# Transformer encoder block: two attention branches, layer norms, expert-choice mixture of experts

A Trainium2 kernel in Tile, and a series of changes to it. Each change is traced through the code, then its result is given.

The kernel first projects 1024 tokens, a 16 by 64 grid, into queries, keys, values and gates: `proj` accumulates 24 matmuls per 128 features and 512 tokens from high and low float32r parts. Generator units in `queue` are advanced by `fill` between the attention steps, 16 windowed (`wg_steps`, branch b) and 16 neighbourhood (`na_steps`, branch a). Branch a keeps its tokens in column order, at position `c * 16 + r`, while branch b and the gates keep row order. The branch outputs and gates pass through the DRAM tiles `ya_d`, `yb_d` and `g_d`; `branch` multiplies them by their weights and gates, and the output projection, norm, router and experts follow. Semaphores between engines and DMAs come from tracked accesses to each tile, slots come from tagged pools, and TensorE's order is the order of the code.

## The inputs

The reference program's inputs, by name, type and shape:

~~~text
x: float32 [1, 1024, 1024]
w_in: float32 [1, 1024, 4352]
b_in: float32 [1, 4352]
rpb: float32 [1, 8, 15, 31]
sink: float32 [1, 8]
w_branch_a: float32 [1, 512, 1024]
w_branch_b: float32 [1, 512, 1024]
w_out: float32 [1, 1024, 1024]
ln1_g: float32 [1, 1024]
ln1_b: float32 [1, 1024]
w_router: float32 [1, 1024, 16]
w_gate: float32 [1, 16, 1024, 2048]
w_up: float32 [1, 16, 1024, 2048]
w_down: float32 [1, 16, 2048, 1024]
ln2_g: float32 [1, 1024]
ln2_b: float32 [1, 1024]
~~~

## The kernel

This version passes the check below. Parts that the changes do not touch are left out, as marked.

~~~python
from contextlib import ExitStack
import concourse.bass as bass
import concourse.tile as tile
from concourse import mybir
from concourse._compat import with_exitstack
from concourse.masks import make_identity
F32 = mybir.dt.float32
F32R = mybir.dt.float32r
I32 = mybir.dt.int32
U32 = mybir.dt.uint32
AF = mybir.ActivationFunctionType
ALU = mybir.AluOpType
PSUM = bass.MemoryType.PSUM
DRAM = bass.MemoryType.DRAM
P = 128
S = 1024
D = 1024
KD = D // P
HD = 64
GRID = 64
E = 16
CAP = 128
DFF = 2048
ALPHA = 2.0 ** 0.25
EPS = 1e-5
NEG = -1e30
BIG = -3.0e38
FILL = 5
FILA = 7
RB = 31 * 16
LH, LL = 3, 2
RAW = 13
BG = 2
N1 = 5
TX = (0, 1, 2, 4, 5)
UJ = 3
EXTRA = {7: (("hh", 1), ("yt", 1)), 9: (("hsh", 1), ("hsl", 1)), 10: (("xsh", 2), ("xsl", 2))}
WAIT = (7, 9, 10)
NA = 5
ZB = 2
SEQ = [0, 0, 0, 0, 0, 1, 0, 1, 1]
# ... lines 42 to 44 left out
MAN = {mybir.EngineType.Pool, mybir.EngineType.DVE}
TP = (0, 1, 2, 3, 4, 5)
N2 = 3
AH = (0, 2, 2, 1, 2, 2, 0, 0)
@with_exitstack
def encoder_block(ctx, tc, x, w_in, b_in, rpb, sink, w_branch_a, w_branch_b, w_out, ln1_g, ln1_b,
# ... lines 51 to 59 left out
    drm = ctx.enter_context(tc.tile_pool(name="drm", bufs=1, space=DRAM))
    ya_d = drm.tile([512, S], F32, name="ya_d")
    yb_d = drm.tile([512, S], F32, name="yb_d")
    g_d = drm.tile([2 * D, S], F32, name="g_d")
    rp_d = drm.tile([2, 8, 16, 8, RB], F32, name="rp_d")
    h_d = drm.tile([S, D], F32, name="h_d")
    acc_d = drm.tile([S, D], F32, name="acc_d")
    cst = ctx.enter_context(tc.tile_pool(name="cst", bufs=1))
    stat = ctx.enter_context(tc.tile_pool(name="stat", bufs=4))
    def f32(ap):
        return ap.bitcast(F32)
    ident = cst.tile([P, P], F32, name="ident")
    make_identity(nc, ident)
    p1 = ctx.enter_context(ExitStack())
    wp = p1.enter_context(tc.tile_pool(name="wp", bufs=2, side="right"))
    def wchunk(src, shape):
        raw = wp.tile(shape, F32, name="wraw", tag="wraw", bufs=3)
        nc.sync.dma_start(raw, src)
        hi = wp.tile(shape, F32R, name="whi", tag="whi")
        nc.scalar.activation(hi, raw, AF.Copy)
        lo = wp.tile(shape, F32R, name="wlo", tag="wlo")
        nc.vector.tensor_tensor(lo, raw, f32(hi), op=ALU.subtract)
        return hi, lo
    def w_in_raw(c):
        raw = wp.tile([P, KD, P], F32, name="wraw", tag="wraw", bufs=3)
        nc.sync.dma_start(raw, win[:, c * P:(c + 1) * P].rearrange("(k p) e -> p k e", p=P))
        return raw
    def w_in_split(raw):
        hi = wp.tile([P, KD, P], F32R, name="whi", tag="whi")
        nc.scalar.activation(hi, raw, AF.Copy)
        lo = wp.tile([P, KD, P], F32R, name="wlo", tag="wlo")
        nc.vector.tensor_tensor(lo, raw, f32(hi), op=ALU.subtract)
        return hi, lo
    att = p1.enter_context(ExitStack())
    pp = att.enter_context(tc.tile_pool(name="pp", bufs=2, space=PSUM))
    acp = att.enter_context(tc.tile_pool(name="acp", bufs=1))
    xp = att.enter_context(tc.tile_pool(name="xp", bufs=1))
    tbp = att.enter_context(tc.tile_pool(name="tbp", bufs=2))
    qkv = att.enter_context(tc.tile_pool(name="qkv", bufs=1))
    vtp = att.enter_context(tc.tile_pool(name="vtp", bufs=1))
    spp = att.enter_context(tc.tile_pool(name="spp", bufs=2))
    prp = att.enter_context(tc.tile_pool(name="prp", bufs=2))
    evp = att.enter_context(tc.tile_pool(name="evp", bufs=3))
    psc = att.enter_context(tc.tile_pool(name="psc", bufs=1, space=PSUM))
    ptp = att.enter_context(tc.tile_pool(name="ptp", bufs=3, space=PSUM))
    pvp = att.enter_context(tc.tile_pool(name="pvp", bufs=1, space=PSUM))
    ctx.enter_context(tc.manual_schedule(engines={mybir.EngineType.PE}))
    xT = {}
    for h in range(2):
        for part in ("hi", "lo"):
            xT[part, h] = xp.tile([P, KD, 512], F32R, name="xT" + part + str(h))
    def x_load(t):
        xt = qkv.tile([P, D], F32, name="xt", tag="k", bufs=6)
        nc.sync.dma_start(xt, x2[t * P:(t + 1) * P, :])
        return xt
    def x_tile(xt, t):
        for h in range(2):
            pt = ptp.tile([P, 4, P], F32, name="pt")
            for j in range(4):
                nc.tensor.transpose(pt[:, j, :], xt[:, (4 * h + j) * P:(4 * h + j + 1) * P], ident)
            sl = slice((t % 4) * P, (t % 4 + 1) * P)
            dst = xT["hi", t // 4][:, 4 * h:4 * h + 4, sl]
            nc.scalar.activation(dst, pt, AF.Copy)
            nc.vector.tensor_tensor(xT["lo", t // 4][:, 4 * h:4 * h + 4, sl], pt, f32(dst), op=ALU.subtract)
    held = {}
    wq, raws = [], []
    def load_raw(n):
        while len(raws) < n and wq:
            c = wq.pop(0)
            raws.append((c, w_in_raw(c)))
    def fetch():
        load_raw(1)
        if raws:
            c, raw = raws.pop(0)
            held["w", c] = w_in_split(raw)
        load_raw(1)
    order = [16, 17, 12, 13]
    brow = evp.tile([34, P], F32, name="brow", tag="e")
# ... lines 138 to 148 left out
    bps = ptp.tile([P, 4, P], F32, name="pt")
    nc.tensor.transpose(bps[:, 0, :34], brow, ident[:34, :34])
    bcol = acp.tile([P, 34], F32, name="bcol")
    nc.vector.tensor_copy(bcol, bps[:, 0, :34])
    def proj(c, nh):
        hi, lo = held["w", c]
        ps = pp.tile([P, 512], F32, name="pj")
        n = 0
        for a, part in ((hi, "hi"), (hi, "lo"), (lo, "hi")):
            for k in range(KD):
                nc.tensor.matmul(ps, a[:, k, :], xT[part, nh][:, k, :], start=(n == 0), stop=(n == 3 * KD - 1))
                n += 1
                yield ps
    def na_table(h):
        t = tbp.tile([P, 896], F32, name="nat", tag="tb")
        for kind, c0, o, w in ((0, 7, 0, 384), (1, 15, 384, 256), (1, 7, 640, 256)):
            base = rp_d[kind, 0, 0, h]
            src = bass.AP(tensor=base.tensor, offset=base.offset + c0 * 16,
                          ap=[[P * RB - 16, 8], [8 * RB, 16], [1, w]])
            nc.gpsimd.dma_start(t[:, o:o + w], src)
        return t
    def by_column(ap, nh):
        return ap.rearrange("p (c r) -> p r c", r=16)[:, 8 * nh:8 * nh + 8, :]
    def by_row(ap):
        return ap.rearrange("p (r c) -> p r c", c=GRID)
    def kside(ps, c, half, khh, kll, view, src_view):
        lo, hi = half * HD, (half + 1) * HD
        src, b = src_view(ps[lo:hi]), bcol[lo:hi, c:c + 1]
        for o in (half, 1 - half):
            nc.scalar.activation(view(khh[o * HD:(o + 1) * HD]), src, AF.Identity, bias=b)
        for o in range(2):
            nc.vector.scalar_tensor_tensor(view(kll[o * HD:(o + 1) * HD]), src, b, f32(view(khh[lo:hi])),
                                           op0=ALU.add, op1=ALU.subtract)
    def qside(src, c, half, qs, view):
        lo, hi = half * HD, (half + 1) * HD
        o = 1 - half
        b = bcol[lo:hi, c:c + 1]
        nc.scalar.activation(view(qs[lo:hi]), src, AF.Identity, bias=b)
        nc.vector.scalar_tensor_tensor(view(qs[o * HD:(o + 1) * HD]), src, b, f32(view(qs[lo:hi])),
                                       op0=ALU.add, op1=ALU.subtract)
    def k_unit(key, c, nh):
        if nh == 0:
            held[key] = ([qkv.tile([P, S], F32R, name="khh", tag="k", bufs=6) for _ in range(2)],
                         [qkv.tile([P, S], F32R, name="kll", tag="k", bufs=6) for _ in range(2)])
        for ps in proj(c, nh):
            yield
        for half in range(2):
            if key == "kB":
                v, sv = lambda ap: ap[:, nh * 512:(nh + 1) * 512], lambda ap: ap
            else:
                v, sv = lambda ap: by_column(ap, nh), by_row
            kside(ps, c, half, held[key][0][half], held[key][1][half], v, sv)
        done.add((key, nh))
    def q_unit(key, c, nh):
        for ps in proj(c, nh):
            yield
        for half in range(2):
            qs = qkv.tile([P, 512], F32R, name="qs", tag="q", bufs=8)
            held.setdefault(key, {})[half, nh] = qs
            qside(ps[half * HD:(half + 1) * HD], c, half, qs, lambda ap: ap)
        done.add((key, nh))
    def qa_unit(key, c, nh):
        if nh == 0:
            held[key] = {(half, g): qkv.tile([P, 512], F32R, name="qs", tag="q", bufs=8)
                         for half in range(2) for g in range(2)}
        for ps in proj(c, nh):
            yield
        for half in range(2):
            for g in range(2):
                src = by_row(ps[half * HD:(half + 1) * HD])[:, :, 32 * g:32 * g + 32]
                qside(src, c, half, held[key][half, g], lambda ap: by_column(ap, nh))
        done.add((key, nh))
    def v_split(key, vt, j0, last):
        pt = ptp.tile([P, 4, P], F32, name="pt")
        for j in range(4):
            nc.tensor.transpose(pt[:, j, :], vt[:, (j0 + j) * P:(j0 + j + 1) * P], ident)
        v = qkv.tile([P, 4, 2, P], F32R, name="vs", tag="v", bufs=4)
        p4 = pt.rearrange("p t (h d) -> p t h d", h=2)
        nc.scalar.activation(v[:, :, :, :HD], p4, AF.Copy)
        nc.vector.tensor_tensor(v[:, :, :, HD:], p4, f32(v[:, :, :, :HD]), op=ALU.subtract)
        held.setdefault(key, []).append(v)
        done.update(last)
    def v_unit(key, c, nh):
        for ps in proj(c, nh):
            yield
        vt = evp.tile([P, 512], F32, name="vt", tag="e")
        nc.scalar.activation(vt, ps, AF.Identity, bias=bcol[:, c:c + 1])
        later.append([8, lambda: v_split(key, vt, 0, [(key, nh)])])
    def va_unit(key, c, nh):
        if nh == 0:
            held["vt", key] = vtp.tile([P, S], F32, name="vta")
        vt = held["vt", key]
        for ps in proj(c, nh):
            yield
        nc.scalar.activation(by_column(vt, nh), by_row(ps), AF.Identity, bias=bcol[:, c:c + 1])
        if nh:
            later.append([8, lambda: v_split(key, vt, 0, [(key, 0)])])
            later.append([14, lambda: v_split(key, vt, 4, [(key, 1)])])
    def g_unit(c, nh):
        for ps in proj(c, nh):
            yield
        gt = evp.tile([P, 512], F32, name="gt", tag="e")
        nc.scalar.activation(gt, ps, AF.Identity, bias=bcol[:, c:c + 1])
        nc.sync.dma_start(g_d[(c - 18) * P:(c - 17) * P, nh * 512:(nh + 1) * 512], gt)
    queue, later, cur, done = [], [], [None], set()
    def fill(n):
# ... lines 255 to 273 left out
        if not queue and cur[0] is None:
            while later:
                later.pop(0)[1]()
    def units(f, *a):
        return [(f, a + (nh,)) for nh in range(2)]
    def qkv_units(i):
        return units(qa_unit, ("q", i), i) + units(k_unit, ("k", i), 4 + i) + units(va_unit, ("v", i), 8 + i)
    gates = [u for d in range(8) for c in (18 + d, 26 + d) for u in units(g_unit, c)]
    def wg_steps(kv, n):
        kBh, kBl = held["kB"]
# ... lines 284 to 287 left out
        W = nk * P
        o = {}
        def scores(g0):
            if g0 == 0:
                o["mx"] = stat.tile([P, 4], F32, name="mx")
                o["st"] = stat.tile([P, 4, 4], F32, name="st")
                o["s"] = spp.tile([P, 4, 384], F32, name="sB", tag="s")
            ps = psc.tile([P, 2, 512], F32, name="sc")
            for g in (g0, g0 + 1):
                q = held["qB", kv, g // 2][g % 2, n // 4][:, (n % 4) * P:(n % 4 + 1) * P]
                for i, kk in enumerate((kBh[kv], kBl[kv])):
                    nc.tensor.matmul(ps[:, g - g0, :W], q, kk[:, kb0 * P:(kb1 + 1) * P], start=(i == 0), stop=(i == 1))
            for g in (g0, g0 + 1):
                nc.vector.tensor_tensor_reduce(out=o["s"][:, g, :W], in0=ps[:, g - g0, :W],
                                               in1=wgt[kv][:, g, off:off + W], scale=0.125, scalar=BIG,
                                               op0=ALU.add, op1=ALU.max, accum_out=o["mx"][:, g:g + 1])
        def soft():
# ... lines 305 to 307 left out
            nc.vector.tensor_scalar(st[:, 0], mx, -1.0, None, op0=ALU.mult)
            nc.vector.tensor_tensor(st[:, 1], sk, mx, op=ALU.subtract)
            nc.scalar.activation(st[:, 1], st[:, 1], AF.Exp)
            for g in range(4):
# ... lines 312 to 315 left out
            for g in range(4):
                nc.gpsimd.tensor_scalar(sS[:, g, :W], sS[:, g, :W], st[:, 3, g:g + 1], 1.0,
                                        op0=ALU.mult, op1=ALU.mult)
        def turn(b):
            if b == 0:
                o["pT"] = prp.tile([P, 3, 2, 512], F32R, name="pTB", tag="pt")
            if b >= nk:
                return
            pT = o["pT"]
            pt = ptp.tile([P, 4, P], F32, name="pt")
            for g in range(4):
                nc.tensor.transpose(pt[:, g, :], o["s"][:, g, b * P:(b + 1) * P], ident)
            ptf = pt.rearrange("p g q -> p (g q)")
            nc.scalar.activation(pT[:, b, 0, :], ptf, AF.Copy)
            nc.vector.tensor_tensor(pT[:, b, 1, :], ptf, f32(pT[:, b, 0, :]), op=ALU.subtract)
        def out_():
            pT = o["pT"]
            po = pvp.tile([P, 512], F32, name="po")
            for b in range(nk):
                kb = kb0 + b
                for i in range(2):
                    nc.tensor.matmul(po, vB[kb // 4][:, kb % 4, kv, :], pT[:, b, i, :],
                                     start=(b == 0 and i == 0), stop=(b == nk - 1 and i == 1))
            p2 = po.rearrange("p (a r q) -> p a r q", r=2, q=P)
            y = evp.tile([P, 2, P], F32, name="yB", tag="e")
            for half in range(2):
                tmp = evp.tile([P, 2, P], F32, name="ytmp", tag="e")
                u, q = half * HD, (1 - half) * HD
                nc.scalar.activation(tmp[u:u + HD], p2[q:q + HD, :, half, :], AF.Copy)
                nc.vector.tensor_tensor(y[u:u + HD], p2[u:u + HD, :, half, :], tmp[u:u + HD], op=ALU.add)
            nc.scalar.dma_start(
# ... lines 347 to 349 left out
    def na_steps(i, half, quad):
# ... lines 351 to 360 left out
        def scores(g0):
            if g0 == 0:
                o["mx"] = stat.tile([P, 4], F32, name="mx")
                o["st"] = stat.tile([P, 4, 4], F32, name="st")
                o["s"] = spp.tile([P, 4, 384], F32, name="sA", tag="s")
            ps = psc.tile([P, 2, 512], F32, name="sc")
# ... lines 367 to 372 left out
            for g in (g0, g0 + 1):
                b = 4 * quad + g
                t0, W = (384, 256) if b == 0 else (640, 256) if b == 7 else (0, 384)
                nc.vector.tensor_tensor_reduce(out=o["s"][:, g, :W], in0=ps[:, g - g0, :W], in1=tab[:, t0:t0 + W],
                                               scale=0.125, scalar=BIG, op0=ALU.add, op1=ALU.max,
                                               accum_out=o["mx"][:, g:g + 1])
        def soft():
            mx, st, sS = o["mx"], o["st"], o["s"]
            nc.vector.tensor_scalar(st[:, 0], mx, -1.0, None, op0=ALU.mult)
            W = [(span[b][1] - span[b][0] + 1) * P for b in span]
            for g in range(4):
                nc.scalar.activation(sS[:, g, :W[g]], sS[:, g, :W[g]], AF.Exp, bias=st[:, 0, g:g + 1],
                                     accum_out=st[:, 2, g:g + 1])
            nc.vector.reciprocal(st[:, 3], st[:, 2])
            for g in range(4):
                nc.gpsimd.tensor_scalar(sS[:, g, :W[g]], sS[:, g, :W[g]], st[:, 3, g:g + 1], 1.0,
                                        op0=ALU.mult, op1=ALU.mult)
        def turn(n):
            if n == 0:
                o["pT"] = prp.tile([P, 2, 11 * P], F32R, name="pTA", tag="pt")
            kt, g0, m, at = use[n]
            pT = o["pT"]
            pt = ptp.tile([P, 4, P], F32, name="pt")
# ... lines 396 to 399 left out
            hi = pT[:, 0, at:at + m * P]
            nc.scalar.activation(hi, ptf, AF.Copy)
            nc.vector.tensor_tensor(pT[:, 1, at:at + m * P], ptf, f32(hi), op=ALU.subtract)
        def out_():
            pT = o["pT"]
            po = pvp.tile([P, 512], F32, name="po")
            for w, (kt, g0, m, at) in enumerate(use):
                for u in range(2):
                    nc.tensor.matmul(po[:, g0 * P:(g0 + m) * P], vA[kt // 4][:, kt % 4, half, :],
                                     pT[:, u, at:at + m * P], start=(w == 0 and u == 0),
                                     stop=(w == len(use) - 1 and u == 1), skip_group_check=True)
            c, q = half * HD, (1 - half) * HD
            tmp = evp.tile([P, 512], F32, name="ytmp", tag="e")
            y = evp.tile([P, 512], F32, name="yA", tag="e")
            nc.scalar.activation(tmp[c:c + HD], po[q:q + HD], AF.Copy)
            nc.vector.tensor_tensor(y[c:c + HD], po[c:c + HD], tmp[c:c + HD], op=ALU.add)
            nc.scalar.dma_start(ya_d[i * P + c:i * P + c + HD, quad * 512:(quad + 1) * 512], y[c:c + HD])
        return ([lambda: scores(0), lambda: (scores(2), soft())], [lambda n=n: turn(n) for n in range(5)], out_)
    queue += units(k_unit, "kB", 16) + units(v_unit, "vB", 17) + units(q_unit, ("qB", 0, 0), 12) \
        + units(q_unit, ("qB", 0, 1), 13)
    cur[0] = queue[0][0](*queue.pop(0)[1])
    for t in range(4, 8):
# ... lines 422 to 424 left out
    sinkb = acp.tile([P, 8], F32, name="sinkb")
    nc.scalar.dma_start(sinkb, bass.AP(tensor=sink.tensor, offset=sink.offset, ap=[[0, P], [1, 8]]))
    dist = evp.tile([P, 384], F32, name="dist", tag="e")
    nc.gpsimd.iota(dist, pattern=[[1, 384]], base=-P, channel_multiplier=-1,
                   allow_small_or_imprecise_dtypes=True)
    nc.vector.scalar_tensor_tensor(dist, dist, -1.0, dist, op0=ALU.mult, op1=ALU.max)
    far = evp.tile([P, 384], F32, name="far", tag="e")
    nc.vector.tensor_scalar(far, dist, float(P), 8.0 * NEG, op0=ALU.is_gt, op1=ALU.mult)
    wgt = []
    for kv in range(2):
        t = tbp.tile([P, 4, 384], F32, name="wgt", tag="tb")
# ... lines 436 to 439 left out
    rp = prp.tile([P, 3, RB], F32, name="rp", tag="pt")
    nc.gpsimd.memset(rp[:, 0, :], NEG)
    for r in range(16):
        r0 = min(max(r - 4, 0), 8)
        nc.gpsimd.dma_start(rp[r * 8:(r + 1) * 8, 0, r0 * 31:(r0 + 8) * 31],
                            bass.AP(tensor=rpb.tensor, offset=rpb.offset + (r0 - r + 7) * 31,
                                    ap=[[15 * 31, 8], [1, 8 * 31]]))
    wide = rp[:, 2, :].rearrange("p (c r) -> p c r", r=16)
    nc.vector.tensor_scalar(wide, rp[:, 0, :].rearrange("p (r c) -> p c r", c=31), 8.0, None, op0=ALU.mult)
    nc.gpsimd.memset(rp[:, 1, :], 8.0 * NEG)
    nc.gpsimd.tensor_copy(rp[:, 1, 7 * 16:23 * 16], rp[:, 2, 7 * 16:23 * 16])
    for kind in range(2):
        nc.gpsimd.dma_start(rp_d[kind].rearrange("c r h x -> (r h) c x"),
                            rp[:, 1 + kind:2 + kind, :].to_broadcast([P, 8, RB]))
    g0 = iter(gates)
    def G(n):
        return [next(g0) for _ in range(n)]
    q1 = [(q_unit, (("qB", 1, c), 14 + c, nh)) for nh in range(2) for c in range(2)]
    na0 = qkv_units(0)
    queue += G(6) + q1 + na0[2:] + G(2) + na0[:2] + G(2)
# ... lines 460 to 462 left out
    queue += list(g0)
    wq.extend([a[1] if f is not g_unit else a[0] for f, a in queue if a[-1] == 0 and a[-2] not in (17, 12, 13)])
    fill(24 * 6)
    steps = [("w", kv, n) for kv in range(2) for n in range(8)]
    steps += [("n", i, half, quad) for i in range(4) for half in range(2) for quad in range(2)]
    prev = prev2 = None
    for x in range(len(steps) + 2):
        st = None
        if x < len(steps):
# ... lines 472 to 477 left out
            if k[0] == "w":
                while any((("qB", k[1], c), k[2] // 4) not in done for c in range(2)):
                    fill(1)
                st = wg_steps(*k[1:])
            else:
                while any(((m, k[1]), nh) not in done for m in "qkv" for nh in range(2)):
                    fill(1)
                st = na_steps(*k[1:])
        seq, heads, turns = [], list(st[0]) if st else [], list(prev[1]) if prev else []
        while heads or turns:
            seq += [heads.pop(0)] if heads else []
            seq += [turns.pop(0)] if turns else []
        for f in seq + ([prev2[2]] if prev2 else []):
            f()
            fill(2 * FILL if x <= 1 else FILA if x < len(steps) and steps[x][0] == "n" else FILL)
        prev2, prev = prev, st
    fill(10 ** 6)
    att.close()
    rt = ctx.enter_context(tc.tile_pool(name="rt", bufs=1, reuse_waits="tile"))
    rawb = ctx.enter_context(tc.tile_pool(name="rawb", bufs=1, reuse_waits="tile"))
    mid = ctx.enter_context(ExitStack())
    mxp = mid.enter_context(tc.tile_pool(name="mxp", bufs=1, reuse_waits="tile"))
    yhp = mid.enter_context(tc.tile_pool(name="yhp", bufs=1, reuse_waits="tile"))
    br = mid.enter_context(ExitStack())
    gp = br.enter_context(tc.tile_pool(name="gp", bufs=5, reuse_waits="tile"))
    wos = p1.enter_context(tc.tile_pool(name="wos", bufs=4, side="right", reuse_waits="tile"))
    zp = br.enter_context(tc.tile_pool(name="zp", bufs=6, space=PSUM, reuse_waits="tile"))
    mix = []
    for i, part in enumerate(("h", "l")):
        big = [rawb.tile([P, 2048], F32R, name="mixa" + part, tag="raw" + str(NA + 2 * i + u)) for u in range(2)]
        mix.append([[big[d // 4][:, (d % 4) * 512:(d % 4 + 1) * 512] for d in range(8)],
                    [mxp.tile([P, 512], F32R, name="mixb" + part + str(d)) for d in range(8)]])
    yT = {}
    for nm, src in (("b", yb_d), ("a", ya_d)):
        yT[nm] = [[yhp.tile([P, S], F32R, name="y" + part, tag="y" + nm + part + str(k)) for k in range(4)]
                  for part in ("h", "l")]
    def y_load(nm, src):
        for k in range(4):
            raw = gp.tile([P, S], F32, name="yraw", tag="g")
            nc.sync.dma_start(raw, src[k * P:(k + 1) * P, :])
            s0, hi, lo = raw, yT[nm][0][k], yT[nm][1][k]
            if nm == "a":
                s0, hi, lo = raw.rearrange("p (c r) -> p r c", r=16), by_row(hi), by_row(lo)
            nc.scalar.activation(hi, s0, AF.Copy)
            nc.vector.tensor_tensor(lo, s0, f32(hi), op=ALU.subtract)
    y_load("b", yb_d)
    wbr = {}
    def w_load(nm, src, d):
        wbr[nm] = wchunk(src[:, d * P:(d + 2) * P].rearrange("(k p) e -> p k e", p=P), [P, 4, 2 * P])
    sg = {}
    def gate(nm, d):
        o, src = (8, wb2) if nm == "b" else (0, wa2)
        if d % 2 == 0:
            w_load(nm, src, d)
        sg[nm, d] = gp.tile([P, S], F32, name="sg", tag="g")
        nc.sync.dma_start(sg[nm, d], g_d[(o + d) * P:(o + d + 1) * P, :])
        nc.scalar.activation(sg[nm, d], sg[nm, d], AF.Sigmoid)
    def branch(nm, d):
        cs = slice((d % 2) * P, (d % 2 + 1) * P)
        g = sg[nm, d]
        for nh in range(2):
            sl = slice(nh * 512, (nh + 1) * 512)
            hi, lo = wbr[nm]
            z = zp.tile([P, 512], F32, name="z")
            n = 0
            for a, u in ((hi, 0), (lo, 0), (hi, 1)):
                for k in range(4):
                    nc.tensor.matmul(z, a[:, k, cs], yT[nm][u][k][:, sl], start=(n == 0), stop=(n == 11))
                    n += 1
            nc.vector.tensor_tensor(g[:, sl], g[:, sl], z, op=ALU.mult)
            if nm == "a":
                nc.gpsimd.tensor_tensor(g[:, sl], g[:, sl], sg["b", d][:, sl], op=ALU.add)
                nc.scalar.activation(mix[0][nh][d], g[:, sl], AF.Copy)
                nc.vector.tensor_tensor(mix[1][nh][d], g[:, sl], f32(mix[0][nh][d]), op=ALU.subtract)
    wor = {}
    def wo_load(pool, k):
        wor[k] = pool.tile([P, D], F32, name="wraw", tag="wraw", bufs=3 if pool is wp else 4)
        nc.sync.dma_start(wor[k], wo2[k * P:(k + 1) * P, :])
    def wo_split(k):
        nm = "b" if k < 4 else "a"
        hi, lo = (yhp.tile([P, D], F32R, name="wo" + part, tag="y" + nm + part + str(k % 4)) for part in ("h", "l"))
        nc.scalar.activation(hi, wor[k], AF.Copy)
        nc.vector.tensor_tensor(lo, wor[k], f32(hi), op=ALU.subtract)
        return hi, lo
    gate("b", 0)
    y_load("a", ya_d)
    for d in range(0, 8, 2):
        work = [(nm, d + u) for u in range(2) for nm in ("b", "a")]
        if d == 4:
            for k in range(4):
                wo_load(wos, k)
        if d == 6:
            work = [(nm, d + u) for nm in ("b", "a") for u in range(2)]
        for nm, u in work:
            if (nm, u) not in sg:
                gate(nm, u)
        if d == 6:
            for k in range(4, 7):
# ... lines 576 to 584 left out
    lnc = mid.enter_context(tc.tile_pool(name="lnc", bufs=1, reuse_waits="tile"))
    lnp = mid.enter_context(tc.tile_pool(name="lnp", bufs=2, reuse_waits="tile"))
    lps = mid.enter_context(tc.tile_pool(name="lps", bufs=2, space=PSUM, reuse_waits="tile"))
    rawa = ctx.enter_context(tc.tile_pool(name="rawa", bufs=1, side="right", reuse_waits="tile"))
    count = [0, 0, 0, 0]
    def rawslot():
        i = count[0] % RAW
        count[0] += 1
        pool = rawa if i < NA else rawb if i < NA + 4 else pools[0]
        return pool.tile([P, 2048], F32, name="raw", tag="raw" + str(i))
    HALF = slice(0, 1024), slice(1024, 2048)
    def load(src, parts=1):
        raw = rawslot()
        r, w = raw.rearrange("p (a b) -> p a b", a=src.shape[1]), src.shape[1] // parts
        for j in range(0, src.shape[1], w):
            nc.sync.dma_start(r[:, j:j + w], src[:, j:j + w])
        return [(raw, slice(0, 2048))] if parts == 1 else [(raw[:, sl], sl) for sl in HALF]
    def load_into(i, after):
        raws = [mtp.tile([P, KD, P], F32, name=n + "raw", tag=n, bufs=b).rearrange("p k d -> p (k d)") for n, b in EXTRA[i]]
        for j, raw in enumerate(raws):
            if after is not None:
                nc.vector.tensor_copy(raw[:, :1], after)
            nc.sync.dma_start(raw, first[i][:, j])
        ahead[i] = list(zip(raws, HALF))
    def gu_src(src, e, f, c):
        return src[0, e, c * 512:(c + 1) * 512, f * 1024:(f + 1) * 1024].rearrange("(k p) f -> p k f", p=P)
    pools = []
    ahead = {}
    def brow_of(pool, v, name):
        t = pool.tile([P, D], F32, name=name)
        nc.scalar.dma_start(t, bass.AP(tensor=v.tensor, offset=v.offset, ap=[[0, P], [1, D]]))
        return t
    g1 = brow_of(lnc, ln1_g, "g1")
    b1 = brow_of(lnc, ln1_b, "b1")
    mhalf = rt.tile([P, 1], F32, name="mhalf")
    nc.gpsimd.memset(mhalf, -0.5)
    wrt = rt.tile([P, KD, E], F32, name="wrt")
    nc.scalar.dma_start(wrt, wr2.rearrange("(k p) e -> p k e", p=P))
    aff = rt.tile([P, 8, E], F32, name="aff")
    srt = [lnc.tile([r, P], F32, name="srt" + str(i)) for i, r in enumerate((80, 80, 48, 48, E, E, 48))]
    for i in (0, 2):
        nc.gpsimd.memset(srt[i], 0.0)
    thr = rt.tile([E, 1], F32, name="thr")
    def norm_stats(z, stt):
        for h in range(2):
            nc.vector.bn_stats(stt[:, 6 * h:6 * h + 6], z[:, h * 512:(h + 1) * 512])
        norm_rest(stt)
    def norm_rest(stt):
        nc.vector.bn_aggr(stt[:, 12:14], stt[:, :12].rearrange("p (c k) -> p c k", k=6))
        nc.vector.tensor_scalar(stt[:, 14:15], stt[:, 13:14], EPS, None, op0=ALU.add)
        nc.gpsimd.tensor_tensor(stt[:, 15:16], stt[:, 14:15], mhalf, op=ALU.pow)
    def norm(z, stt, g, b, o, eng):
        norm_stats(z, stt)
        nc.vector.tensor_scalar(z, z, stt[:, 12:13], stt[:, 15:16], op0=ALU.subtract, op1=ALU.mult)
        nc.vector.tensor_tensor(z, z, g, op=ALU.mult)
        eng.tensor_tensor(o, z, b, op=ALU.add)
    def bitonic(a, b, n, d):
        while d:
            x, y = (v[:n].rearrange("p (n u d) -> p n u d", u=2, d=d) for v in (a, b))
            nc.vector.tensor_tensor(y[:, :, 0, :], x[:, :, 0, :], x[:, :, 1, :], op=ALU.max)
            nc.vector.tensor_tensor(y[:, :, 1, :], x[:, :, 0, :], x[:, :, 1, :], op=ALU.min)
            a, b, d = b, a, d // 2
            yield
        return a
    def sort(x, y, n):
        for r in range(8):
            for h in range(2):
                c, o = x[:n, 64 * h:64 * h + 64], y[:n, 64 * h + 8 * r:64 * h + 8 * r + 8]
                nc.vector.max(o, c)
                if r < 7:
                    nc.vector.match_replace(c, o, c, -2.0)
            yield
        for h, op in ((0, ALU.max), (1, ALU.min)):
            nc.vector.scalar_tensor_tensor(x[:n, 64 * h:64 * h + 64], y[:n, 64:], -1.0, y[:n, :64], op0=ALU.mult, op1=op)
        yield
        return (yield from bitonic(x, y, n, 32))
    def put(dst, q, p, sign):
        for h in range(2):
            sl = slice(64 * h, 64 * h + 64)
            nc.vector.tensor_scalar(dst[q:q + E, sl], p[:, sl], sign * (1.0 - 2.0 * h), None, op0=ALU.mult)
    def merge(n):
        b = srt[5] if held["top"] is srt[4] else srt[4]
        nc.vector.scalar_tensor_tensor(b, n, -1.0, held["top"][:E], op0=ALU.mult, op1=ALU.max)
        held["top"] = yield from bitonic(b, srt[9 - srt.index(b)], E, 64)
# ... lines 669 to 691 left out
    def out_tile(t):
        ts = slice(t * P, (t + 1) * P)
        m = slice((t % 4) * P, (t % 4 + 1) * P)
        xr = lnp.tile([P, D], F32, name="xr")
        nc.sync.dma_start(xr, x2[ts, :])
        z = lnp.tile([P, D], F32, name="z1", bufs=ZB)
        po = [lps.tile([P, 512], F32, name="po1", tag="po1", bufs=4) for _ in range(2)]
        stt = stat.tile([P, 16], F32, name="ln")
# ... lines 700 to 722 left out
        def store():
            nc.scalar.activation(xr, z, AF.Copy, scale=ALPHA)
            nc.scalar.dma_start(h_d[ts, :], z)
            nc.scalar.dma_start(acc_d[ts, :], xr)
# ... lines 727 to 730 left out
    def route_tile(t, h1):
        hT = [lnp.tile([P, 4, P], F32, name="hT" + str(h), bufs=1) for h in range(2)]
        for h in range(2):
            pt = lps.tile([P, 4, P], F32, name="pt1", tag="pt1", bufs=3)
# ... lines 735 to 741 left out
        pl = lps.tile([P, 512], F32, name="pl", tag="pl", bufs=1)
        for k in range(KD):
            nc.tensor.matmul(pl[:, :E], hT[k // 4][:, k % 4, :], wrt[:, k, :], start=(k == 0), stop=(k == KD - 1))
        sm = stat.tile([P, 4], F32, name="sm")
        ex = stat.tile([P, E], F32, name="ex")
# ... lines 747 to 751 left out
        p3 = lps.tile([P, 4, P], F32, name="pt1", tag="pt1", bufs=3)
# ... lines 753 to 758 left out
    def background(n):
        while bg and n:
            if next(bg[0], 0) == 0:
                bg.pop(0)
            n -= 1
# ... lines 764 to 778 left out
    def warm(n):
        wm = lps.tile([P, 4, P], F32, name="pt1", tag="pt1", bufs=3)
        for i in range(n):
            nc.tensor.matmul(wm[:, 0, :], ident, ident, start=(i == 0), stop=(i == n - 1))
# ... lines 783 to 792 left out
    mps = moe.enter_context(tc.tile_pool(name="mps", bufs=2, space=PSUM, reuse_waits="tile"))
    BF16 = mybir.dt.bfloat16
    iot = rt.tile([P, P], F32, name="iot")
    nc.gpsimd.iota(iot, pattern=[[1, P]], base=0, channel_multiplier=-1, allow_small_or_imprecise_dtypes=True)
    tri = rt.tile([P, P], BF16, name="tri")
    nc.vector.tensor_scalar(tri, iot, 0.0, None, op0=ALU.is_gt)
    oneb = rt.tile([P, P], BF16, name="oneb")
    nc.gpsimd.memset(oneb, 1.0)
    out_ = rt.tile([P, 8, E], F32, name="outs")
    onef = out_[:E].rearrange("p t e -> p (t e)")
    nc.gpsimd.memset(onef, 1.0)
    slots = rt.tile([P, P], BF16, name="slots")
    nc.gpsimd.iota(slots, pattern=[[1, P]], base=0, channel_multiplier=0, allow_small_or_imprecise_dtypes=True)
    rhs = rt.tile([P, 8, E, 5], BF16, name="rhs")
    for t in range(8):
        nc.gpsimd.memset(rhs[:, t, :, 1], float(t * P))
    pid = rt.tile([P, 1], F32, name="pid")
    nc.gpsimd.iota(pid, pattern=[[0, 1]], base=0, channel_multiplier=1, allow_small_or_imprecise_dtypes=True)
    nc.vector.tensor_copy(rhs[:, :, :, 0], pid[:, :, None].to_broadcast([P, 8, E]))
    dg = rt.tile([E, E], F32, name="dg")
    nc.vector.tensor_scalar(dg, ident[:E, :E], thr, None, op0=ALU.mult)
    pb = mps.tile([P, 512], F32, name="gu", tag="gu", bufs=4)[:, None, :]
    nc.tensor.matmul(pb[:, 0, :E], onef, dg, start=True, stop=True)
    cmp = rt.tile([P, 8, 2, E], BF16, name="cmp")
    prod = rt.tile([P, 8, 2, E], F32, name="prod")
    slot = rt.tile([P, 8, E], F32, name="slot")
    tmp = iot.rearrange("p (t e) -> p t e", t=8)
    def rank(e0, e1):
# ... lines 821 to 825 left out
        pc = mps.tile([P, 4, P], F32, name="mt").rearrange("p a b -> p (a b)")[:, :16 * n]
# ... lines 827 to 842 left out
    row = rt.tile([P, 1], F32, name="row")
    picks = {}
    def choose(e):
        match(e)
        pick(e)
        return fetch_rows(e)
    def match(e):
        oh = rtp.tile([P, 8, P], BF16, name="oh", bufs=1)
        nc.vector.tensor_tensor(oh, slots[:, None, :].to_broadcast([P, 8, P]),
                                slot[:, :, e:e + 1].to_broadcast([P, 8, P]), op=ALU.is_equal)
        picks["oh", e] = oh
    def pick(e):
        oh = picks["oh", e]
        pg = picks["pg", e] = mps.tile([P, 4, P], F32, name="mt")
        for t in range(8):
            nc.tensor.matmul(pg[:, 0, :5], oh[:, t, :], rhs[:, t, e, :], start=(t == 0), stop=(t == 7))
    def fetch_rows(e):
        pg = picks["pg", e]
        g = rtp.tile([P, 8], F32, name="gsl", bufs=4)
        idx = rtp.tile([P, 1], I32, name="idx", bufs=4)
# ... lines 863 to 869 left out
        xg = mtp.tile([P, D], F32, name="xg", tag="xg")
# ... lines 871 to 873 left out
    rawp = moe.enter_context(tc.tile_pool(name="rawp", bufs=1, reuse_waits="tile"))
    hlp = moe.enter_context(tc.tile_pool(name="hlp", bufs=1, reuse_waits="tile"))
    mtp = moe.enter_context(tc.tile_pool(name="mtp", bufs=1, reuse_waits="tile"))
    rtp = moe.enter_context(tc.tile_pool(name="rtp", bufs=2, reuse_waits="tile"))
# ... lines 878 to 884 left out
    def halves(src, parts=1):
        n = src.shape[1] // 2
        return [(src[:, n * h:n * (h + 1)], parts) for h in range(2)]
    def down_src(s, c):
        r0 = (s % 2) * 1024 + c * 512
        return w_down[0, s // 2, r0:r0 + 512, :].rearrange("(k p) d -> p k d", p=P)
# ... lines 891 to 906 left out
    def split_hi(u):
        raws = ahead.pop(u, None) or load(*plan[u])
        hi = hlp.tile([P, 2048], F32R, name="mhi", tag="hi", bufs=LH + 1)
        for src, sl in raws:
            nc.scalar.activation(hi[:, sl], src, AF.Copy)
        part[u] = [raws, hi]
        count[1] += 1
    def split_lo(u):
        raws, hi = part[u]
        lo = hlp.tile([P, 2048], F32R, name="mlo", tag="lo", bufs=LL + 1)
        for src, sl in raws:
            nc.vector.tensor_tensor(lo[:, sl], src, f32(hi[:, sl]), op=ALU.subtract)
        part[u] = [(hi[:, sl], lo[:, sl]) for sl in HALF]
        count[2] += 1
    def unit():
        u = count[3]
        while count[1] < min(u + LH + 1, len(plan)):
            split_hi(count[1])
        while count[2] < min(u + LL + 1, len(plan)):
            split_lo(count[2])
        count[3] += 1
        return part.pop(u)
    def split_half(src, hi, lo, h):
        pt = mps.tile([P, 4, P], F32, name="mt")
        for j in range(4):
            nc.tensor.transpose(pt[:, j, :], src[:, (4 * h + j) * P:(4 * h + j + 1) * P], ident)
        hs = hi[:, 4 * h:4 * h + 4, :]
        nc.scalar.activation(hs, pt, AF.Copy)
        nc.vector.tensor_tensor(lo[:, 4 * h:4 * h + 4, :], pt, f32(hs), op=ALU.subtract)
    def pair(name, bufs):
        return [mtp.tile([P, KD, P], F32R, name=name + u, tag=name + u, bufs=bufs) for u in ("h", "l")]
    def split_T(src, name, bufs):
        p = pair(name, bufs)
        for h in range(2):
            split_half(src, *p, h)
        return p
    def gemm(banks, st, w, k0, first, last):
        for j, (hi, lo) in enumerate(w):
            k = k0 + j
            for b in range(2):
                sl = slice(b * 512, (b + 1) * 512)
                for n, (a, ww) in enumerate(((st[0], hi), (st[0], lo), (st[1], hi))):
                    nc.tensor.matmul(banks[b], a[:, k, :], ww[:, sl], start=(first and j == 0 and n == 0),
                                     stop=(last and j == len(w) - 1 and n == 2))
    def gemm_cols(bank, st, w, j0):
        for j, (hi, lo) in enumerate(w, j0):
            for u in range(2):
                k, sl = 2 * j + u, slice(u * 512, (u + 1) * 512)
                for n, (a, ww) in enumerate(((st[0], hi), (st[0], lo), (st[1], hi))):
                    nc.tensor.matmul(bank, a[:, k, :], ww[:, sl], start=(k == 0 and n == 0), stop=(k == 7 and n == 2))
    st8 = {}
    def down(s):
        e, f = divmod(s, 2)
        if f == 0:
            st8["y", e] = [mps.tile([P, 512], F32, name="yb", tag="yb") for _ in range(2)]
# ... lines 962 to 967 left out
        if f == 1:
# ... lines 969 to 976 left out
            yt = mtp.tile([P, D], F32, name="yt", tag="yt")
# ... lines 978 to 990 left out
    def experts(s):
        e, f = divmod(s, 2)
        more = f == 0 and e + 1 < E
        if s < 2 * E:
            gb = [mps.tile([P, 512], F32, name="gu", tag="gu", bufs=4) for _ in range(2)]
# ... lines 996 to 1014 left out
        if s == 2 * E - 1:
            place = st8["place"] = mtp.tile([P, 8, P], F32R, name="place", tag="xg")
            for t in range(8):
                nc.vector.tensor_scalar(place[:, t, :], slots, float(t * P), row, op0=ALU.add, op1=ALU.is_equal)
        ub = [mps.tile([P, 512], F32, name="gu", tag="gu", bufs=4) for _ in range(2)]
        hh = mtp.tile([P, 1024], F32, name="hh", tag="hh")
        def silu():
            for b in range(2):
                nc.scalar.activation(hh[:, b * 512:(b + 1) * 512], gb[b], AF.Silu)
        def act(b):
            sl = slice(b * 512, (b + 1) * 512)
            nc.vector.tensor_tensor(hh[:, sl], hh[:, sl], ub[b], op=ALU.mult)
# ... lines 1027 to 1050 left out
    def acc_load(u):
        a = load(acc_d[u * 2 * P:(u + 1) * 2 * P, :].rearrange("(k p) d -> p k d", p=P), 2)
        accs.extend(r for r, _ in a)
# ... lines 1054 to 1060 left out
    def bank(t):
        if t % 4 < 2:
            return mps.tile([P, 512], F32, name="gu", tag="gu", bufs=4)
        if t % 4 == 2:
            return mps.tile([P, 4, P], F32, name="mt").rearrange("p a b -> p (a b)")
        return mps.tile([P, 512], F32, name="yb", tag="yb")
    halves = [slice(h * 512, (h + 1) * 512) for h in range(2)]
    stts = {}
    def total(t):
        z = [bank(t) for _ in range(2)]
        for h, sl in enumerate(halves):
            nc.tensor.matmul(z[h], ident, accs[t][:, sl], start=True, stop=False)
        for h, sl in enumerate(halves):
            for i in range(2):
                nc.tensor.matmul(z[h], place[:, t, :], st8["y"][i][:, sl], start=False, stop=(i == 1))
        return z
    def stats(t):
        z, stt = total(t), stat.tile([P, 16], F32, name="ln")
# ... lines 1079 to 1105 left out
_INS = ['x', 'w_in', 'b_in', 'rpb', 'sink', 'w_branch_a', 'w_branch_b', 'w_out', 'ln1_g', 'ln1_b',
        'w_router', 'w_gate', 'w_up', 'w_down', 'ln2_g', 'ln2_b']
_OUTS = [((1, 1024, 1024), 'float32')]
def kernel(**inputs):
# ... lines 1110 to 1116 left out
    for name in _INS:
        a = _np.ascontiguousarray(inputs[name])
        arrays[f"in_{name}_dram"] = a
        args.append(nc.dram_tensor(f"in_{name}_dram", a.shape, _mybir.dt.from_np(a.dtype), kind="ExternalInput").ap())
    for i, (shape, dtype) in enumerate(_OUTS):
        dt = _mybir.dt.from_np(_np.dtype(dtype))
        args.append(nc.dram_tensor(f"out_{i}_dram", shape, dt, kind="ExternalOutput").ap())
# ... lines 1124 to 1129 left out
~~~

## The check

Each version is built for the chip and then run in the instruction-level simulator with its race detector on. The run must end, and the outputs must be finite and agree with the reference within bounds. A version can fail by a data race (a PSUM bank conflict among them), a semaphore race, a deadlock, NaN or inf, wrong values, a read of memory that it has not written, or a refusal by the build. The simulator fills memory that was never written with NaN and refuses most reads of bytes that still belong to an earlier tile. Tile gives a tile its slot at its first write; tiles of one tag take their slots in the order in which the code first writes them, while other ready work may be reordered; a deadlock over slots is found when the kernel is built.

## Change 1, to the kernel above

~~~diff
--- before.py
+++ after.py
@@ -61,7 +61,7 @@
     ya_d = drm.tile([512, S], F32, name="ya_d")
     yb_d = drm.tile([512, S], F32, name="yb_d")
     g_d = drm.tile([2 * D, S], F32, name="g_d")
-    rp_d = drm.tile([2, 8, 16, 8, RB], F32, name="rp_d")
+    rp_d = drm.tile([2, 16, 8, RB], F32, name="rp_d")
     h_d = drm.tile([S, D], F32, name="h_d")
     acc_d = drm.tile([S, D], F32, name="acc_d")
     cst = ctx.enter_context(tc.tile_pool(name="cst", bufs=1))
@@ -162,10 +162,10 @@
     def na_table(h):
         t = tbp.tile([P, 896], F32, name="nat", tag="tb")
         for kind, c0, o, w in ((0, 7, 0, 384), (1, 15, 384, 256), (1, 7, 640, 256)):
-            base = rp_d[kind, 0, 0, h]
-            src = bass.AP(tensor=base.tensor, offset=base.offset + c0 * 16,
-                          ap=[[P * RB - 16, 8], [8 * RB, 16], [1, w]])
-            nc.gpsimd.dma_start(t[:, o:o + w], src)
+            base = rp_d[kind, 0, h]
+            for c in range(8):
+                src = bass.AP(tensor=base.tensor, offset=base.offset + (c0 - c) * 16, ap=[[8 * RB, 16], [1, w]])
+                nc.gpsimd.dma_start(t[c * 16:(c + 1) * 16, o:o + w], src)
         return t
     def by_column(ap, nh):
         return ap.rearrange("p (c r) -> p r c", r=16)[:, 8 * nh:8 * nh + 8, :]
@@ -449,8 +449,7 @@
     nc.gpsimd.memset(rp[:, 1, :], 8.0 * NEG)
     nc.gpsimd.tensor_copy(rp[:, 1, 7 * 16:23 * 16], rp[:, 2, 7 * 16:23 * 16])
     for kind in range(2):
-        nc.gpsimd.dma_start(rp_d[kind].rearrange("c r h x -> (r h) c x"),
-                            rp[:, 1 + kind:2 + kind, :].to_broadcast([P, 8, RB]))
+        nc.gpsimd.dma_start(rp_d[kind].rearrange("r h x -> (r h) x"), rp[:, 1 + kind, :])
     g0 = iter(gates)
     def G(n):
         return [next(g0) for _ in range(n)]
~~~

The change drops the eight-fold copy axis from `rp_d`, stores each kind once, and makes `na_table` fill each `nat` span with eight 16-partition DMAs in place of one. Two things are to be checked: whether the offset `(c0 - c) * 16` gives every partition group the elements that copy `c` supplied, and whether every hand-built read of `rp_d` is ordered after the DMA that stores that kind.

In the old `rp_d` consecutive copies lie `P * RB` elements apart, so the step `P * RB - 16` takes group `c` to copy `c` at element `(c0 - c) * 16`, and `8 * RB` walks 16 grid rows at head `h`. The new pattern starts at `base.offset + (c0 - c) * 16`, keeps `[8 * RB, 16]` and `[1, w]`, and fills partitions `c * 16` to `c * 16 + 15`. The smallest start is (7 - 7) * 16 = 0 and the largest end is 15 * 16 + 256 = 496, which is `RB`. The eight copies were identical, so every partition receives the same elements.

The store sends partition `r * 8 + h` of `rp[:, 1 + kind, :]` to row `(r h)` of that kind, 128 rows of 496. Each read carries `tensor=base.tensor`, the handle of `rp_d`, and stays within its kind's rows. The overlap is therefore tracked, and the read waits for the store's completion semaphore, which the Trainium skill's page "DMA: Bandwidth & Descriptors" names as what orders a DMA after an earlier DMA's write.

Verdict: it passes the check.

Result: the version passed the check.

## Change 2, to the kernel above

~~~diff
--- before.py
+++ after.py
@@ -515,11 +515,8 @@
         for k in range(4):
             raw = gp.tile([P, S], F32, name="yraw", tag="g")
             nc.sync.dma_start(raw, src[k * P:(k + 1) * P, :])
-            s0, hi, lo = raw, yT[nm][0][k], yT[nm][1][k]
-            if nm == "a":
-                s0, hi, lo = raw.rearrange("p (c r) -> p r c", r=16), by_row(hi), by_row(lo)
-            nc.scalar.activation(hi, s0, AF.Copy)
-            nc.vector.tensor_tensor(lo, s0, f32(hi), op=ALU.subtract)
+            nc.scalar.activation(yT[nm][0][k], raw, AF.Copy)
+            nc.vector.tensor_tensor(yT[nm][1][k], raw, f32(yT[nm][0][k]), op=ALU.subtract)
     y_load("b", yb_d)
     wbr = {}
     def w_load(nm, src, d):
@@ -542,7 +539,11 @@
             n = 0
             for a, u in ((hi, 0), (lo, 0), (hi, 1)):
                 for k in range(4):
-                    nc.tensor.matmul(z, a[:, k, cs], yT[nm][u][k][:, sl], start=(n == 0), stop=(n == 11))
+                    y, zo = yT[nm][u][k][:, sl], z
+                    if nm == "a":
+                        y = yT[nm][u][k].rearrange("p (c r) -> p r c", r=16)[:, 8 * nh:8 * nh + 8, :]
+                        zo = z.rearrange("p (r c) -> p r c", c=GRID)
+                    nc.tensor.matmul(zo, a[:, k, cs], y, start=(n == 0), stop=(n == 11))
                     n += 1
             nc.vector.tensor_tensor(g[:, sl], g[:, sl], z, op=ALU.mult)
             if nm == "a":
~~~

The change splits branch a's output in its stored column order and moves the reordering to row order into the matmuls of `branch`, through views of `yT` and `z`. Two things are to be checked: whether the strided `yT` view is a legal moving operand that pairs each token with its element of `zo`, and whether the twelve matmuls through `zo` accumulate over exactly the columns of `z` read afterwards.

`ya_d` holds branch a at position `c * 16 + r`, and `yT` now keeps that order. The view for `nh` has 128 partitions and 8 by 64 = 512 elements, with steps 1 and 16; its largest index is 63 * 16 + 15 = 1023, inside the tile's row. The Trainium skill's page "SBUF — State Buffer" states that partitions come from dim 0 and later dims are element steps, which this view obeys, and 512 columns is the moving limit. Element (r, c) is the token at grid row 8 * nh + r, column c. Its destination is column r * 64 + c of `z`, row-order token nh * 512 + r * 64 + c, the token that `g[:, sl]` holds there.

`z` is 512 float32, 2,048 bytes, one bank. `zo` has steps 64 and 1 over 8 by 64, so it names columns 0 to 511 once each. All twelve matmuls, three products by four `k`, use that view. Only `n == 0` starts the group and eleven accumulate. The multiply reads `z` itself, the same tile, so it waits for the twelfth.

Verdict: it passes the check.

Result: the version passed the check.

## Change 3, to the kernel above

~~~diff
--- before.py
+++ after.py
@@ -277,7 +277,7 @@
     def units(f, *a):
         return [(f, a + (nh,)) for nh in range(2)]
     def qkv_units(i):
-        return units(qa_unit, ("q", i), i) + units(k_unit, ("k", i), 4 + i) + units(va_unit, ("v", i), 8 + i)
+        return units(q_unit, ("q", i), i) + units(k_unit, ("k", i), 4 + i) + units(v_unit, ("v", i), 8 + i)
     gates = [u for d in range(8) for c in (18 + d, 26 + d) for u in units(g_unit, c)]
     def wg_steps(kv, n):
         kBh, kBl = held["kB"]
~~~

The change makes `qkv_units` build the queries and values of branch a with `q_unit` and `v_unit` in place of `qa_unit` and `va_unit`. Two things are to be checked: whether the `qs` and `vs` tiles hold tokens in the order that `na_steps`, `khh` and `nat` assume, and whether each `vt` under tag `e` can keep its slot until `v_split` without blocking later tiles.

`qa_unit` writes through `by_column`, so a `qs` tile holds 32 grid columns at positions `c * 16 + r`. `q_unit` passes `lambda ap: ap`, so its tile holds row-order tokens from `nh * 512`, and each block of 128 positions is two grid rows of 64. `k_unit` still stores `("k", i)` by column, and `na_table` still fills partition `c * 16 + r` for column `c`, row `r` of a block. Position 17 of the first tile is token 17, row 0 and column 17, but `tab` adds the bias of row 1, column 1, and `y_load` reads column 17 of `ya_d` as token 65.

The values break too, later, in `out_`: `vA[kt // 4][:, kt % 4, half, :]` holds grid rows 2 * kt and 2 * kt + 1, while the probabilities of key block `kt` belong to columns 8 * kt to 8 * kt + 7.

`vt` holds one of three `e` slots until `v_split` transposes it; `out_` needs two at a time, a `ytmp` and `yA` or `yB`, which fit beside it. Nothing blocks there, and branch a combines and places mismatched tokens.

Verdict: it gives wrong values.

Result: the version gave wrong values.

~~~text
output 0 (1, 1024, 1024): relative error 7.158e-02 (under 2e-2 is asked for); farthest at (0, 493, 169): -10.92747688293457 for -17.3128662109375
~~~
